# A change to a kernel

A Trainium2 kernel in raw Bass. Each change is traced through the code before it is run; then its result is given, and at the end why.

## The inputs

From the reference program:

~~~python
D_MODEL = 1024
BATCH = 1
SEQ = 512
DEPTH = 1
DEC_BATCH = 1
DEC_SEQ = 64
PAST_LEN = 256
CHUNK = 64
QBLOCK = 128
HEAD_DIM = 64
A_HEADS = 8
A_KV_HEADS = 2
IDX_HEADS = 8
IDX_DIM = 64
B_HEADS = 4
TOPK_MAX = 256
D_FF = -(-8 * D_MODEL // (3 * 256)) * 256
ROPE_THETA = 10000.0
EPS = 1e-6
A_WIDTH = A_HEADS * HEAD_DIM
A_KV_WIDTH = A_KV_HEADS * HEAD_DIM
IDX_Q_WIDTH = IDX_HEADS * IDX_DIM
B_QK_WIDTH = B_HEADS * 2 * HEAD_DIM
B_V_WIDTH = B_HEADS * 2 * HEAD_DIM
IN_SPLITS = (A_WIDTH, A_KV_WIDTH, A_KV_WIDTH, IDX_Q_WIDTH, IDX_DIM, IDX_HEADS,
             B_QK_WIDTH, B_QK_WIDTH, B_V_WIDTH, D_MODEL, D_MODEL)
IN_COLS = sum(IN_SPLITS)
SPLIT_POINTS = tuple(sum(IN_SPLITS[:i + 1]) for i in range(len(IN_SPLITS) - 1))
IDX_SCALE = (IDX_HEADS * IDX_DIM) ** -0.5
ATTN_SCALE = HEAD_DIM ** -0.5
kernel_name = 'hybrid_dsa_diff_stream_encoder_step'
_drawn_inputs = setup_inputs
def setup_inputs(seed: int = 0) -> dict:
    key = jax.random.key(seed)
    ks = jax.random.split(key, 32)
    D = D_MODEL
    def nrm(k, shape, scale):
        return jax.random.normal(k, shape, jnp.float32) * scale
    return {
        'x_prompt': nrm(ks[0], (BATCH, SEQ, D), 1.0),
        'x_sample': nrm(ks[1], (DEC_BATCH, DEC_SEQ, D), 1.0),
        'cache_a_k': nrm(ks[2], (DEPTH, DEC_BATCH, PAST_LEN, A_KV_HEADS, HEAD_DIM), 1.0),
        'cache_a_v': nrm(ks[3], (DEPTH, DEC_BATCH, PAST_LEN, A_KV_HEADS, HEAD_DIM), 1.0),
        'cache_idx_k': nrm(ks[4], (DEPTH, DEC_BATCH, PAST_LEN, IDX_DIM), 1.0),
        'cache_b_k': nrm(ks[5], (DEPTH, DEC_BATCH, PAST_LEN, B_HEADS, 2, HEAD_DIM), 1.0),
        'cache_b_v': nrm(ks[6], (DEPTH, DEC_BATCH, PAST_LEN, B_HEADS, 2 * HEAD_DIM), 1.0),
        'c_prompt': nrm(ks[7], (BATCH, D), 1.0),
        'c_sample': nrm(ks[8], (DEC_BATCH, D), 1.0),
        'w_ada': nrm(ks[9], (DEPTH, D, 6 * D), 0.5 * D ** -0.5),
        'b_ada': nrm(ks[10], (DEPTH, 6 * D), 0.02),
        'g_pre_mix': 1.0 + nrm(ks[11], (DEPTH, D), 0.05),
        'g_post_mix': 1.0 + nrm(ks[12], (DEPTH, D), 0.05),
        'g_pre_ffn': 1.0 + nrm(ks[13], (DEPTH, D), 0.05),
        'g_post_ffn': 1.0 + nrm(ks[14], (DEPTH, D), 0.05),
        'w_in': nrm(ks[15], (DEPTH, D, IN_COLS), D ** -0.5),
        'lam_q1': nrm(ks[16], (DEPTH, HEAD_DIM), 0.1),
        'lam_k1': nrm(ks[17], (DEPTH, HEAD_DIM), 0.1),
        'lam_q2': nrm(ks[18], (DEPTH, HEAD_DIM), 0.1),
        'lam_k2': nrm(ks[19], (DEPTH, HEAD_DIM), 0.1),
        'w_o_a': nrm(ks[20], (DEPTH, A_WIDTH, D), A_WIDTH ** -0.5),
        'w_o_b': nrm(ks[21], (DEPTH, B_V_WIDTH, D), B_V_WIDTH ** -0.5),
        'w_out': nrm(ks[22], (DEPTH, D, D), D ** -0.5),
        'w_gate': nrm(ks[23], (DEPTH, D, D_FF), D ** -0.5),
        'w_up': nrm(ks[24], (DEPTH, D, D_FF), D ** -0.5),
        'w_down': nrm(ks[25], (DEPTH, D_FF, D), D_FF ** -0.5),
    }
def setup_inputs(seed=0):
    import zlib
    import numpy as np
    out = dict(_drawn_inputs(seed))
    spreads = {}
    factors = {'g_post_mix': 3.707, 'g_pre_ffn': 2.902, 'g_post_ffn': 3.882}
    for name, (base, spread) in spreads.items():
        noise = np.random.default_rng([zlib.crc32(name.encode()), seed]).standard_normal(out[name].shape)
        drawn = base * np.exp(spread * noise) if base else spread * noise
        out[name] = __import__('jax').numpy.asarray(drawn.astype(out[name].dtype))
    for name, factor in factors.items():
        out[name] = (out[name] * factor).astype(out[name].dtype)
    return out
~~~

## The kernel

This version passes the check below. Parts that the changes do not touch are left out, as marked.

~~~python
import math
from contextlib import ExitStack
import numpy as np
import concourse.bass as bass
from concourse import mybir
F32 = mybir.dt.float32
F32R = mybir.dt.float32r
ALU = mybir.AluOpType
ACT = mybir.ActivationFunctionType
AX = mybir.AxisListType
P = 128
D = 1024
KC = D // P
NS, NP_ = 64, 512
T = NS + NP_
HALF = T // 2
# ... lines 17 to 19 left out
FF = 2816
FC = FF // P
AW, AKV, IQ, IH = 512, 128, 512, 8
BW = 512
TOPK_P, TOPK_S = min(256, NP_ // 4), min(256, (PAST + NS) // 4)
VW = AKV + BW
VWI = VW + IH
# ... lines 27 to 33 left out
FAR = 1e30
BLK_DOWN = FC // 2
KH = KC // 2
# ... lines 37 to 42 stand in the diff
NMOV = [max(n, 256) for n in NKEY]
NBLK = [-(-n // P) for n in NKEY]
VBLK = [0, 3, 3, 3, 3]
QUSE = [NS, P, P, P, P]
# ... lines 47 to 50 left out
RING, RAW, RAW0 = 3, 3, 7
RAW_A = 6
RAW_V = 7
N_ADA0, N_ADA, QW = 16, 32, 256
# ... lines 55 to 65 left out
    ch += FILL_B + FILL_A
    ch += [("wo", d) for d in range(KC)]
    return ch
# ... lines 69 to 74 stand in the diff
T_MADE = ("T1", "T3", "T2", "T4")
CH = plan()
C_OUT = len(CH)
# ... lines 78 to 80 left out
ROPES = [c for c in CH if c[0] in ("ki", "qi", "kb", "qb", "ka", "qa")]
ROPE_AT = {c: i for i, c in enumerate(ROPES)}
KTILES = [c for c in ROPES if c[0][0] == "k"]
# ... lines 84 to 134 left out
    for _ in rounds:
# ... lines 136 to 186 left out
def build(nc, a, o):
    with ExitStack() as ctx:
        base = -(-nc.sbuf_base // 64) * 64
        at = {"x": base}
        def own_hi_at(a0):
            return -(-(a0 + 2 * KC * T * 4) // 64) * 64
        def sb(name, shape, dt=F32, where=None):
            n = int(np.prod(shape[1:])) * 4
            off = where
            if where is None:
                off = at["x"]
                at["x"] += -(-n // 32) * 32
            assert off + n <= nc.sbuf_usable_end, name
            return nc.alloc_sbuf_tensor_at(name, shape, dt, offset=off), off + n
        cos, _ = sb("cos", [P, T])
        sin, _ = sb("sin", [P, T])
        off_cos, off_sin = base, base + T * 4
        off_cs = at["x"]
        cf, _ = sb("cf", [P, KC, 32])
        row, _ = sb("row", [P, QW])
        ident, _ = sb("ident", [P, P])
        ones, _ = sb("ones", [P, P])
        ada, _ = sb("ada", [P, 48, 2])
        bada, _ = sb("bada", [P, 48, 2])
        gains, _ = sb("gains", [P, 4, KC])
        gs, _ = sb("gs", [P, 2, KC, 2])
        gg, _ = sb("gg", [P, 2, KC, 2])
        ct, _ = sb("ct", [P, KC, 2])
        hmask, _ = sb("hmask", [P, 2])
        wis, _ = sb("wis", [P, 5, IH])
        lam, _ = sb("lam", [P, 3])
        eps, _ = sb("eps", [P, 1])
        nmx, _ = sb("nmx", [P, NU, 2])
        esum, _ = sb("esum", [P, NU, 2])
        rsum, _ = sb("rsum", [P, NU, 2])
        nlr, _ = sb("nlr", [P, 20])
        osq, _ = sb("osq", [P, 20])
        orms, _ = sb("orms", [P, 20])
        top8, _ = sb("top8", [P, 8])
        scratch, _ = sb("scratch", [P, 1])
        shift_g, _ = sb("shift_g", [P, 2])
        shift_u, _ = sb("shift_u", [P, 2])
        raw_off = at["x"]
        raw, _ = sb("raw", [P, RAW, 1024])
        off_whi = at["x"]
        whi, _ = sb("whi", [P, RING, 1024], F32R)
        off_wlo = at["x"]
        wlo, _ = sb("wlo", [P, RING, 1024], F32R)
        h_off = at["x"]
        hh, e1 = sb("hh", [P, KC, T], F32R)
        hl, _ = sb("hl", [P, KC, T], F32R)
# ... lines 238 to 240 left out
        A0 = at["x"]
# ... lines 242 to 245 left out
        oT, _ = sb("oT", [P, KC, T], F32, A0)
# ... lines 247 to 303 left out
        x1, _ = sb("x1", [P, KC, T], F32, A0)
        off_sq1 = -(-(off_oth + 96) // 64) * 64
        sq1, off_ymo = sb("sq1", [P, KC, T], F32, off_sq1)
        ymo, off_hf1 = sb("ymo", [P, KC, T], F32, off_ymo)
# ... lines 308 to 312 left out
        off_r1 = n
        rstd1, n = sb("rstd1", [P, T], F32, n)
        rms1, n = sb("rms1", [P, T], F32, n)
        assert n <= A1
        rstd2, _ = sb("rstd2", [P, T], F32, A1)
        own_hi, off_p1 = sb("own_hi", [P, 1024], F32R, own_hi_at(A0))
        off_own_lo = A1 + 3072
# ... lines 320 to 330 stand in the diff
        assert off_b[3] + KC * HX * 4 <= A0
        SLOT, TB, FT = 512 * 4, KH * HX * 4, T * 4
        off_sraw = A0 + KC * T * 4
        sraw, n = sb("sraw", [P, 4, 1024], F32, off_sraw)
        off_k0 = n
        assert off_k0 + SLOT <= own_hi_at(A0)
        off_k0_lo = off_p1
# ... lines 338 to 340 left out
        off_s = -(-n // 64) * 64
        ssum, off_t2 = sb("ssum", [P, 4, 512], F32, off_s)
        off_t3 = off_sq1
        assert off_t2 + TB <= off_sq1
        off_kk1 = off_t3 + 2 * TB
        assert off_kk1 + 4 * SLOT <= off_ymo
        off_k3 = off_ymo + 3 * TB
# ... lines 348 to 357 left out
        gt, _ = sb("gt", [P, T], F32, off_cos)
# ... lines 359 to 366 left out
        fl = [sb(f"fl{t}", [P, T], F32R, off_f[t])[0] for t in range(FC)]
# ... lines 368 to 370 left out
        fh = [sb(f"fh{t}", [P, T], F32R, places[t // 2][0] + t % 2 * FT)[0] for t in range(FC)]
        FH_AFTER = [places[t // 2][1] for t in range(FC)]
        BD = BLK_DOWN * P * 4
        rawd, n = sb("rawd", [P, 2, BLK_DOWN * P], F32, off_sraw)
        dhi0, n = sb("dhi0", [P, BLK_DOWN * P], F32R, n)
        assert n <= off_k0 + SLOT
        dlo0, n = sb("dlo0", [P, BLK_DOWN * P], F32R, off_kk1)
        assert n <= off_kk1 + 4 * SLOT
        dhi1, n = sb("dhi1", [P, BLK_DOWN * P], F32R, off_s)
# ... lines 380 to 389 stand in the diff
        pj = [pj4[:, 0:2, :], pj4[:, 2:4, :]]
        lg = pb("lg", [P, 2, 512])
        tb = pb("tb", [P, 512])
        pvb = pb("pvb", [P, 512])
        def sem(name):
            return ctx.enter_context(nc.semaphore(name))
        c_in, misc_in, trig_in, vcache_in = sem("c_in"), sem("misc_in"), sem("trig_in"), sem("vcache_in")
        xres_in = sem("xres_in")
        raw0_in = [sem(f"raw0_in{i}") for i in range(RAW0)]
        raw_in = [sem(f"raw_in{i}") for i in range(RAW)]
        rawa_in = [sem(f"rawa_in{i}") for i in range(RAW_A)]
        x_in = [sem(f"x_in{i}") for i in range(2)]
        down_in = [sem(f"down_in{i}") for i in range(2)]
        cache_in = [sem(f"cache_in{i}") for i in range(len(KTILES))]
# ... lines 404 to 410 stand in the diff
        w_hi = sem("w_hi")
        w_lo = sem("w_lo")
        gs_ready, xn_ready, hf_act = sem("gs_ready"), sem("xn_ready"), sem("hf_act")
# ... lines 414 to 416 left out
        down_used = sem("down_used")
        pj_full = sem("pj_full")
        pj_act = sem("pj_act")
# ... lines 420 to 423 left out
        sq_ready, rstd_ready, x1_ready = sem("sq_ready"), sem("rstd_ready"), sem("x1_ready")
# ... lines 425 to 433 left out
                                                sem("o_ready"))
        on_rms, on_ready, osq_ready = sem("on_rms"), sem("on_ready"), sem("osq_ready")
        ot_hi, ot_lo = sem("ot_hi"), sem("ot_lo")
# ... lines 437 to 444 stand in the diff
        sraw_in = [sem(f"sraw_in{i}") for i in range(4)]
        s_ready, st_hi, st_lo, st_full = sem("s_ready"), sem("st_hi"), sem("st_lo"), sem("st_full")
        t_ready, t_hi, t_lo, pads = sem("t_ready"), sem("t_hi"), sem("t_lo"), sem("pads")
# ... lines 448 to 451 left out
        d_hi, d_lo = sem("d_hi"), sem("d_lo")
        first_full, first_out, sg_ready = sem("first_full"), sem("first_out"), sem("sg_ready")
        SCHED = schedule()
        takers = []
        tile_of = {}
# ... lines 457 to 460 left out
        tile("A", "stat0")
        for s in SCHED:
            if s[0] == "end":
                tile("A", s[1])
            elif s[0] == "v":
                tile("A", ("v", s[1]))
            elif s[0] == "otr":
                tile("A" if s[2] in OT_ACT else "D", ("otr", s[2]))
        for d in range(KC):
            tile("D", ("ob", d))
            tile("D", ("oa", d))
        T_OUT = len(takers)
        takers += ["A"] * KC
        T_GU = len(takers)
# ... lines 475 to 481 stand in the diff
        def taken(n, who):
            return takers[:n + 1].count(who)
        def pj_free(pe, n):
            if n >= 2:
                who = takers[n - 2]
                pe.wait_ge(pj_act if who == "A" else pj_dve, taken(n - 2, who))
        SPANS = ((1, 0, NS), (0, NS, T))
        HALF_SPANS = (((1, 0, NS), (0, NS, HALF)), ((0, HALF, T),))
        COLS = (slice(0, HALF), slice(HALF, T))
        S_BANK = (pvb[:, 0:HALF], lg[:, 0, 0:HALF])
        def two(ap):
            return ap.rearrange("p (a b) -> p a b", a=2)
        def pj_view(n):
            return pj[n % 2][:, :, 0:HALF]
# ... lines 496 to 505 left out
        def wait_down(eng, d, k):
            if d >= 0:
                if k == 0:
                    eng.wait_ge(down_used, d + 1)
                else:
                    eng.wait_ge(pj_full, full(T_DN + d))
# ... lines 512 to 516 left out
        def wait_pair_lo(eng, i):
            wait_operand_lo(eng, i, POOL_LO[-1])
            wait_operand_lo(eng, i, N_PROD - 1)
        def wait_down_lo(eng, d, k):
            if d:
# ... lines 522 to 527 stand in the diff
            return N_PROD * i + k + 1
        def operand_free(eng, i, k):
            if i:
                eng.wait_ge(st_full, made(i - 1, k))
            elif k == 0:
                eng.wait_ge(pj_full, full(T_OUT + KC - 1))
# ... lines 534 to 564 left out
            eng.wait_ge(pj_act, taken(tile_of[c], "A"))
# ... lines 566 to 611 left out
        def _(sp):
# ... lines 613 to 688 left out
            for h in range(2):
                sp.dma_start(xres[h][:, :, :], a["xT"][:, :, COLS[h]]).then_inc(xres_in, 16)
            for c in range(C_OUT + 10, C_GU + N_STD):
                load(c)
            for i in range(N_PAIR):
                for m in range(2):
                    if i < 2:
                        sp.wait_ge(pj_full, full(T_OUT + KC - 1))
                    else:
# ... lines 698 to 703 stand in the diff
                        wait_pair_lo(sp, N_PAIR - 2 + k)
                    elif d == 1:
                        sp.wait_ge(d_lo_vec, k + 1)
# ... lines 707 to 716 stand in the diff
                sp.wait_ge(s, 16)
        @block.scalar
        def _(act):
            def hi(c):
# ... lines 721 to 723 left out
                act.activation(parts_of(c)[0], raw_of(c), ACT.Copy).then_inc(w_hi, 1)
            def hi_v(k):
                act.wait_ge(rawv_in[k % RAW_V], 16 * (k // RAW_V + 1))
                act.activation(wv_h[:, k, :], rawv[:, k % RAW_V, :], ACT.Copy).then_inc(wv_hi, 1)
            act.dma_start(ct[:, :, :], a["cT"]).then_inc(c_in, 16)
            for dst, src in ((ident, "ident"), (bada, "bada"), (gains, "gains"), (lamv, "lamv"), (hmask, "hmask")):
                act.dma_start(dst[...], a[src]).then_inc(misc_in, 16)
# ... lines 731 to 733 left out
            def rows(n):
# ... lines 735 to 737 left out
                act.activation(row[:, :], lg[:, n % 2, 0:QW], ACT.Copy).then_inc(ada_sb, 1)
            def rms(tile, dst, n):
                act.wait_ge(pj_full, full(tile))
# ... lines 741 to 743 left out
            def modulate0(kc):
# ... lines 745 to 748 left out
                for w, c0, c1 in SPANS:
                    ins = act.activation(hf0[:, kc % 3, c0:c1], xt[:, kc, c0:c1], ACT.Identity,
                                         bias=ada[:, kc, w:w + 1], scale=gs[:, 0, kc, w:w + 1])
# ... lines 752 to 793 left out
            def rope_split(c):
# ... lines 795 to 798 left out
                if name in KT_AT:
# ... lines 800 to 802 left out
                    dst = kz_of(name)
# ... lines 804 to 835 left out
            for s in SCHED:
# ... lines 837 to 872 left out
                elif s[0] == "exp":
# ... lines 874 to 880 left out
                    for m in range(2):
                        src = lg[:, m, 0:NKEY[t]] if diff else ee[:, u % 3, m, 0:NKEY[t]]
                        ins = act.activation(ee[:, u % 3, m, 0:NKEY[t]], src, ACT.Exp, bias=nmx[:, u, m:m + 1],
                                             scale=-1.0, accum_out=esum[:, u, m:m + 1])
# ... lines 885 to 906 left out
            for d in range(KC):
# ... lines 908 to 911 left out
                act.activation(mh[:, d, :], mt[:, :], ACT.Copy).then_inc(m_hi, 1)
                hi(AT[("wo", d)] + RING)
            def y_tile(n, d, sq):
                act.wait_ge(pj_full, full(n))
                act.activation(two(sq[:, d, :]), pj_view(n), ACT.Square).then_inc(ysq_ready, 1)
                gained(ymo[:, d, :], 0, n, d, 0)
                gained(ymo[:, d, :], 0, n, d, 1).then_inc(pj_act, 1)
            def gained(dst, norm, n, d, h):
                for w, c0, c1 in HALF_SPANS[h]:
                    ins = act.activation(dst[:, c0:c1], pj[n % 2][:, h, c0 - h * HALF:c1 - h * HALF], ACT.Copy,
                                         scale=gg[:, norm, d, w:w + 1])
                return ins
            def rms_half(h):
                act.activation(rms1[:, COLS[h]], S_BANK[h], ACT.Sqrt, bias=eps[:, 0:1], scale=1.0 / D).then_inc(rms_ready, 1)
            def square_free(d):
                if d >= 3:
                    act.wait_ge(acc_ready, N_SUM0 + d - 2)
# ... lines 929 to 947 stand in the diff
                ada_period(KC + d)
                y_tile(T_OUT + d, d, sq1)
                hi(C_OUT + d + RING)
            hi(C_GU + 1)
            ada_period(2 * KC - 1)
            for h in range(2):
                for d in (KC - 2, KC - 1):
                    n = T_OUT + d
                    if h:
                        act.wait_ge(pj_full, full(n))
                    else:
                        act.wait_ge(y7_full, d - KC + 3)
                    act.activation(sq1[:, d, COLS[h]], pj[n % 2][:, h, 0:HALF], ACT.Square).then_inc(ysq_ready, 1)
                    ins = gained(ymo[:, d, :], 0, n, d, h)
                    if h:
                        ins.then_inc(pj_act, 1)
# ... lines 964 to 966 left out
            act.activation(hf1[1][:, :, HALF:HALF + 2], ada[:, 3 * KC:4 * KC, :], ACT.Copy).then_inc(shift_ready, 1)
            act.wait_ge(pads, 1)
            def scaled(h, kc):
                act.wait_ge(x1_ready, h * KC // 2 + kc // 2 + 1)
                for w, c0, c1 in HALF_SPANS[h]:
                    ins = act.activation(hf1[h][:, kc, c0 - h * HALF:c1 - h * HALF], x1[:, kc, c0:c1], ACT.Copy,
                                         scale=gs[:, 1, kc, w:w + 1])
# ... lines 974 to 1037 left out
            def hi_down(d, k):
                act.wait_ge(down_in[k], 16 * (d + 1))
                if d:
                    wait_down(act, d - 1, k)
                else:
                    wait_pair_lo(act, N_PAIR - 1)
                    act.wait_ge(st_full, made(N_PAIR - 1, k))
                act.activation(dhi[k][:, :], rawd[:, k, :], ACT.Copy).then_inc(d_hi, 1)
            def f_whole(t0, t1):
                for t in range(t0, t1):
                    act.wait_ge(f_ready, t + 1)
                    act.wait_ge(st_full, made(N_PAIR - 1, FH_AFTER[t]))
                    act.activation(fh[t][:, :], fx[t][:, :], ACT.Copy).then_inc(f_hi, 1)
# ... lines 1051 to 1064 left out
            hi_down(0, 1)
            f_whole(6, 10)
            silu(N_PAIR - 1)
            f_whole(10, FC)
# ... lines 1069 to 1079 stand in the diff
            pool.memset(ones[:, :], 1.0).then_inc(consts, 1)
            pool.memset(eps[:, :], EPS).then_inc(consts, 1)
            def lo(c):
# ... lines 1083 to 1089 left out
                pool.tensor_tensor(rest, raw_of(c), whole.bitcast(F32), ALU.subtract).then_inc(w_lo, 1)
# ... lines 1091 to 1130 left out
            for i in range(N_PAIR):
                if i:
                    pool.wait_ge(st_full, made(i - 1, 5))
                for k in POOL_LO:
# ... lines 1135 to 1137 left out
                    pool.tensor_tensor(op_lo[k][:, :], src, op_hi[k][:, :].bitcast(F32), ALU.subtract).then_inc(st_lo, 1)
                if i == 0:
                    pool.memset(acc2[:, :], 0.0).then_inc(acc_zero, 1)
                    pool.wait_ge(acc_zero, 2)
            def lo_down(d, k):
# ... lines 1143 to 1145 left out
                pool.tensor_tensor(dlo[k][:, :], rawd[:, k, :], dhi[k][:, :].bitcast(F32), ALU.subtract)\
                    .then_inc(d_lo, 1)
            for d in range(KC - 1):
# ... lines 1149 to 1160 stand in the diff
            def link(ins):
                chain[0] += 1
                ins.then_inc(dve, 1)
# ... lines 1164 to 1174 left out
            def scale0(half):
                v.wait_ge(ada_done, half + 1)
                k0, k1 = 4 * half, 4 * half + 4
                for w in range(2):
                    v.scalar_tensor_tensor(out=gs[:, 0, k0:k1, w], in0=ada[:, KC + k0:KC + k1, w], scalar=1.0,
                                           in1=gains[:, 0, k0:k1], op0=ALU.add, op1=ALU.mult).then_inc(gs_ready, 1)
            def normalise(kc):
                v.tensor_tensor(xt[:, kc, :], xt[:, kc, :], rstd0[:, :], ALU.mult).then_inc(xn_ready, 1)
# ... lines 1183 to 1246 left out
            def rope_lo_part(c):
# ... lines 1248 to 1250 left out
                if name in KT_AT:
                    dst = kz_of(name)
# ... lines 1253 to 1266 left out
            for s in SCHED:
# ... lines 1268 to 1315 left out
                elif s[0] == "qk":
# ... lines 1317 to 1324 left out
                    else:
                        v.wait_ge(tr_ready, sets_before(u - 2))
                        m_ = mb[:, MBOFF[t]:MBOFF[t] + n]
                        for m in range(2):
                            ins = v.tensor_tensor_reduce(out=ee[:, u % 3, m, 0:n], in0=lg[:, m, 0:n], in1=m_, scale=1.0,
                                                         scalar=FAR, op0=ALU.add, op1=ALU.min,
                                                         accum_out=nmx[:, u, m:m + 1])
# ... lines 1332 to 1405 left out
            def product(h, i):
                r2 = rstd1[:, COLS[h]].unsqueeze(1).to_broadcast([P, 2, HALF])
                y2 = ymo[:, 2 * i:2 * i + 2, COLS[h]]
                v.tensor_tensor(y2, y2, r2, ALU.mult).then_inc(yr_ready, 1)
            def residual(h, i):
                v.wait_ge(yr_ready, h * KC // 2 + i + 1)
                v.tensor_tensor(x1[:, 2 * i:2 * i + 2, COLS[h]], ymo[:, 2 * i:2 * i + 2, COLS[h]],
                                xres[h][:, 2 * i:2 * i + 2, :], ALU.add).then_inc(x1_ready, 1)
# ... lines 1414 to 1581 left out
            def down_rest(k):
                v.wait_ge(d_hi, k + 1)
                v.wait_ge(st_full, made(N_PAIR - 1, 2 if k == 0 else 1))
                v.tensor_tensor(dlo[k][:, :], rawd[:, k, :], dhi[k][:, :].bitcast(F32), ALU.subtract).then_inc(d_lo_vec, 1)
# ... lines 1586 to 1588 left out
            combine(N_PAIR - 1)
            rest_of_f(6, 8)
            down_rest(1)
            rest_of_f(8, 14)
# ... lines 1593 to 1609 stand in the diff
            def ada_chunk(k):
                n, kc = divmod(k, KC)
                if k < N_ADA0:
                    pe.wait_ge(raw0_in[k % RAW0], 16 * (k // RAW0 + 1))
# ... lines 1614 to 1700 left out
            for s in SCHED:
# ... lines 1702 to 1764 left out
                elif s[0] == "pv":
# ... lines 1766 to 1771 left out
                    for m in range(1 if diff else 2):
# ... lines 1773 to 1775 left out
                        at_ = m * P
# ... lines 1777 to 1853 left out
            for h in range(2):
                for q in range(2, 4):
# ... lines 1856 to 1862 left out
                    if h:
                        ins.then_inc(pj_full, 1)
# ... lines 1865 to 1867 left out
            def product(i, k):
                wait_operand_lo(pe, i, k)
                bank = (tb, lg[:, 0, :], lg[:, 1, :], pj4[:, 1, :], pj4[:, 2, :], pj4[:, 0, :], pvb)[k]
# ... lines 1871 to 1874 left out
                elif k == 3:
                    pe.wait_ge(pj_dve, taken(T_GU + N_STD - 1, "D"))
                name = PRODUCTS[k][1]
                if i == 0 and name in T_ORDER:
                    pe.wait_ge(t_lo, T_ORDER.index(name) + 1)
                for b in range(KH):
                    for j, (w, x) in enumerate(((op_hi, 0), (op_hi, 1), (op_lo, 0))):
                        ins = mm(bank[:, 0:HX], w[k][:, b * P:(b + 1) * P], moving[name][x][:, b, :],
                                 start=(b == 0 and j == 0), stop=(b == KH - 1 and j == 2))
                ins.then_inc(st_full, 1)
            for i in range(N_PAIR):
# ... lines 1886 to 1905 stand in the diff
                    wait_down_lo(pe, d, k)
                    for b in range(BLK_DOWN):
                        kc = BLK_DOWN * k + b
# ... lines 1909 to 1932 stand in the diff
    pe.matmul(dst, qh[:, q], kt[:, 0, m, k], start=True, stop=False)
    pe.matmul(dst, ql[:, q], kt[:, 0, m, k], start=False, stop=False)
    return pe.matmul(dst, qh[:, q], kt[:, 1, m, k], start=False, stop=True)
# ... lines 1936 to 1945 left out
IN_CHUNKS = ([(("ki", 0), pair(C_KI, C_KI))]
# ... lines 1947 to 1955 left out
def kernel(**inputs):
# ... lines 1957 to 1965 left out
    w_in = x["w_in"][0]
    ws = [chunk(w_in[:, cols]) for _, cols in IN_CHUNKS]
    rows_a = [r for j in range(4) for b in (j, j + 4) for r in range(b * HD, (b + 1) * HD)]
    w_o = _np.concatenate([x["w_o_a"][0][rows_a], x["w_o_b"][0]], axis=0)
    ws += [chunk(w_o[:, d * P:(d + 1) * P]) for d in range(KC)]
    ws += [chunk(x["w_out"][0][:, d * P:(d + 1) * P]) for d in range(KC)]
    for i in range(FC):
        ws += [chunk(x[n][0][:, i * P:(i + 1) * P]) for n in ("w_gate", "w_up")]
# ... lines 1974 to 1979 stand in the diff
    pos = _np.concatenate([PAST + _np.arange(NS), _np.arange(NP_)]).astype(_np.float32)
    half = HD // 2
    inv = (1.0 / (_np.float32(10000.0) ** (_np.arange(half, dtype=_np.float32) / _np.float32(half)))).astype(_np.float32)
    ang = (pos[None, :] * inv[:, None]).astype(_np.float32)
# ... lines 1984 to 1987 left out
    for name, j in KTILES:
        a_, b_ = ck[name] if name in ck else [x["cache_b_k"][0, 0, :, j, m] for m in range(2)]
        both = _np.concatenate([a_, b_], axis=1).T
# ... lines 1991 to 1997 stand in the diff
        "gains": _np.stack([columns(x[n][0]) for n in ("g_pre_mix", "g_post_mix", "g_pre_ffn", "g_post_ffn")], axis=1),
        "lamv": _np.broadcast_to(_np.stack([x[n][0] for n in ("lam_q1", "lam_q2", "lam_k1", "lam_k2")])[None], (P, 4, HD)),
        "hmask": _np.stack([own == 0, own == 1], axis=1).astype(_np.float32),
        "cos": _np.tile(cos, (4, 1)), "sin": _np.concatenate([-sin, -sin, sin, sin], axis=0),
        "ident": _np.eye(P, dtype=_np.float32),
        "cache_k": _np.stack(caches), "cache_v": cv.reshape(2, P, VW).transpose(1, 0, 2),
    }
    arrays = {k: _np.ascontiguousarray(v) for k, v in arrays.items()}
# ... lines 2006 to 2016 stand in the diff
    vs = r["out_v_s"]
    kb = _np.stack([k[KT_AT[("kb", h)]] for h in range(4)], axis=1)
    res = [y[NS:].reshape(1, NP_, D), y[:NS].reshape(1, NS, D)]
# ... lines 2020 to 2024 left out
    return tuple(_np.ascontiguousarray(t) for t in res)
~~~

## The check

Each version is built for the chip and then run in the instruction-level simulator with its race detector on. The run must end, and the outputs must be finite and agree with the reference within bounds. A version can fail by a data race, a semaphore race, a deadlock, NaN or inf, wrong values, a read of memory that it has not written, or a refusal by the build. The simulator fills memory that was never written with NaN and refuses most reads of bytes that still belong to an earlier tile.

## Change 1, to the kernel above

~~~diff
--- before.py
+++ after.py
@@ -37,6 +37,8 @@
 N_STD = 4
 N_PAIR = FC - N_STD // 2
 HX = HALF + 2
+NT = P
+NA = T - NT
 QCOL = [0] + [NS + P * i for i in range(4)]
 KCOL = [0] + [PAST + NS] * 4
 NKEY = [PAST + NS, P, 2 * P, 3 * P, 4 * P]
@@ -69,6 +71,10 @@
 PRODUCTS = (("A11", "B11"), ("S2", "T2"), ("A12", "B21"), ("S1", "T1"), ("S3", "T3"), ("A22", "T4"), ("S4", "B22"))
 POOL_LO = (3, 4, 5)
 HI_FIRST = (0, 3, 4, 5, 1, 2, 6)
+STEP_AFTER = (2, 3, 4, 5, 6, 8, 9, 10, 12, 13)
+N_EARLY = len(STEP_AFTER)
+STEP_SLOT = [j % 3 for j in range(N_EARLY)] + [1, 2, 0, 3, 4, 5, 1, 2, 0, 3, 4, 5]
+STEP_POOL = (15, 17, 19, 21)
 SUMS = ("S1", "S2", "S3", "S4")
 N_PROD = len(PRODUCTS)
 T_ORDER = ("T2", "T1", "T3", "T4")
@@ -320,11 +326,9 @@
         own_lo, n = sb("own_lo", [P, 1024], F32R, off_own_lo)
         assert n <= nc.sbuf_usable_end
         acc1, _ = sb("acc1", [P, T], F32, off_cos)
-        acc2, _ = sb("acc2", [P, T], F32, off_cs + 64)
+        acc2, _ = sb("acc2", [P, NA], F32, off_cs + 64)
         ft, _ = sb("ft", [P, T], F32, off_cos)
         sg, _ = sb("sg", [P, T], F32, off_sin)
-        rms3, _ = sb("rms3", [P, T], F32, off_cos)
-        rstd3, _ = sb("rstd3", [P, T], F32, off_sin)
         off_b = [h_off, h_off + KC * HX * 4, off_l2, off_l2 + KC * HX * 4]
         hh2 = [sb(f"hh2_{h}", [P, KC, HX], F32R, off_b[h])[0] for h in range(2)]
         hl2 = [sb(f"hl2_{h}", [P, KC, HX], F32R, off_b[2 + h])[0] for h in range(2)]
@@ -380,10 +384,27 @@
         dlo1, n = sb("dlo1", [P, BLK_DOWN * P], F32R, n)
         assert n <= off_t2 + TB
         dhi, dlo = [dhi0, dhi1], [dlo0, dlo1]
-        off_y = [raw_off, raw_off + 2 * FT, off_b[1] + TB, off_b[3] + TB]
-        ymix = [sb(f"ymix{i}", [P, 2, T], F32, off_y[i])[0] for i in range(KC // 2)]
-        sq2 = [sb(f"sq2_{i}", [P, T], F32, at_)[0] for i, at_ in enumerate((own_hi_at(A0), off_k0_lo + SLOT, off_k3))]
+        off_y = [raw_off, raw_off + 2 * NA * 4, off_b[1] + TB, off_b[3] + TB]
+        ymix = [sb(f"ymix{i}", [P, 2, NA], F32, off_y[i])[0] for i in range(KC // 2)]
+        ROW = D * 4
+        off_e = off_sraw + 3 * BD
+        off_sq = (off_e + 2 * ROW, off_s + 2 * BD, off_kk1 + BD)
+        assert off_sq[0] + NA * 4 <= off_s and off_sq[1] + NA * 4 <= off_t3 and off_sq[2] + NA * 4 <= off_ymo
+        sq2 = [sb(f"sq2_{i}", [P, NA], F32, off_sq[i])[0] for i in range(3)]
+        rms3, _ = sb("rms3", [P, NA], F32, off_sq[0])
+        off_step = [(raw_off + 4 * NA * 4, off_r1 + 2 * FT), (off_k3, off_cos), (off_e, off_e + ROW),
+                    (off_sraw, off_sraw + ROW), (off_sraw + 2 * ROW, off_sraw + 3 * ROW), (off_s, off_s + ROW)]
+        assert off_step[0][0] + ROW <= off_whi and off_step[0][1] + ROW <= off_own_lo and off_k3 + ROW <= off_hf1
+        assert off_cos + ROW <= off_cs + 64 and off_step[4][1] + ROW <= off_e and off_s + 2 * ROW <= off_s + 2 * BD
+        wt_raw = [sb(f"wt_raw{s}", [P, D], F32, at_[0])[0] for s, at_ in enumerate(off_step)]
+        wt_lo = [sb(f"wt_lo{s}", [P, D], F32R, at_[0])[0] for s, at_ in enumerate(off_step)]
+        wt_hi = [sb(f"wt_hi{s}", [P, D], F32R, at_[1])[0] for s, at_ in enumerate(off_step)]
+        gT, _ = sb("gT", [P, D], F32, off_kk1)
+        ytok, _ = sb("ytok", [P, D], F32, off_step[1][0])
+        junk, _ = sb("junk", [P, 512], F32, off_step[1][1])
+        tstat = top8
         g_raw = nc.dram_tensor("g_raw", (KC, P, 2, T), F32, kind="Internal").ap()
+        g_row = nc.dram_tensor("g_row", (1, P, KC), F32, kind="Internal").ap()
         def pb(name, shape):
             return ctx.enter_context(nc.psum_tensor(name, shape, F32))
         pj4 = pb("pj", [P, 4, 512])
@@ -404,7 +425,6 @@
         k_out = [sem(f"k_out{i}") for i in range(len(KTILES))]
         vp_out, vs_out = sem("vp_out"), sem("vs_out")
         y_out = sem("y_out")
-        y_base = sem("y_base")
         g_out = [sem(f"g_out{i}") for i in range(2)]
         g_in = [sem(f"g_in{i}") for i in range(2)]
         gate_ready = sem("gate_ready")
@@ -437,8 +457,12 @@
         m_ready, m_hi, m_lo = sem("m_ready"), sem("m_hi"), sem("m_lo")
         ysq_ready, acc_ready, acc_zero = sem("ysq_ready"), sem("acc_ready"), sem("acc_zero")
         yr_ready = sem("yr_ready")
-        last_full, last_out = sem("last_full"), sem("last_out")
-        stat3_full, rms3_ready, yr3_ready = sem("stat3_full"), sem("rms3_ready"), sem("yr3_ready")
+        step_hi, step_lo, step_used = sem("step_hi"), sem("step_lo"), sem("step_used")
+        g_row_in = sem("g_row_in")
+        xt_full, xt_out = sem("xt_full"), sem("xt_out")
+        tok_full, tok_sq, tok_y = sem("tok_full"), sem("tok_sq"), sem("tok_y")
+        stat3_full, rms3_ready, yr3_ready, x2_ready = (sem("stat3_full"), sem("rms3_ready"), sem("yr3_ready"),
+                                                       sem("x2_ready"))
         gg_ready = sem("gg_ready")
         f_ready, f_hi, f_lo = sem("f_ready"), sem("f_hi"), sem("f_lo")
         y7_full, stat_full, rms_ready, shift_ready = sem("y7_full"), sem("stat_full"), sem("rms_ready"), sem("shift_ready")
@@ -475,7 +499,6 @@
         takers += ["D"] * N_STD
         T_DN = len(takers)
         takers += ["A"] * KC
-        tile_of["stat3"] = len(takers); takers.append("A")
         N_SUM0 = (KC - 1) + (KC - 2)
         def full(n):
             return n + 1
@@ -522,6 +545,32 @@
                 eng.wait_ge(d_lo, 2 * (d - 1) + k + 1)
             else:
                 eng.wait_ge(d_lo_vec, k + 1)
+        def step_free(eng, j):
+            s = STEP_SLOT[j]
+            last = [m for m in range(j) if STEP_SLOT[m] == s]
+            if last:
+                eng.wait_ge(step_used, last[-1] + 1)
+            elif s < 3:
+                eng.wait_ge(st_full, made(N_PAIR - 1, N_PROD - 1))
+                eng.wait_ge(f_ready, FC)
+            else:
+                eng.wait_ge(d_lo, 2 * (KC - 1))
+                if s == 4:
+                    eng.wait_ge(down_used, KC)
+                elif s == 5:
+                    eng.wait_ge(pj_full, full(T_DN + KC - 1))
+        def step_rest(eng, j):
+            s = STEP_SLOT[j]
+            eng.wait_ge(step_hi, j + 1)
+            return eng.tensor_tensor(wt_lo[s][:, :], wt_raw[s][:, :], wt_hi[s][:, :].bitcast(F32), ALU.subtract)
+        def step_raw_there(eng, j):
+            s = STEP_SLOT[j]
+            eng.wait_ge(raw0_in[s], 16 * (len(range(s, N_ADA0, RAW0)) + STEP_SLOT[:j].count(s) + 1))
+        def wait_step_lo(eng, j):
+            if j in STEP_POOL:
+                eng.wait_ge(d_lo, 2 * (KC - 1) + STEP_POOL.index(j) + 1)
+            else:
+                eng.wait_ge(step_lo, sum(m not in STEP_POOL for m in range(j + 1)))
         def whole(i, k):
             return N_PROD * i + (HI_FIRST.index(k) if i == 0 else k) + 1
         def made(i, k):
@@ -698,6 +747,10 @@
                         wait_pair_lo(sp, i - 2)
                     sp.dma_start(sraw[:, 2 * (i % 2) + m, :], a["w_s"][S_OUT + KC + N_STD + 2 * i + m])\
                       .then_inc(sraw_in[2 * (i % 2) + m], 16)
+            def load_step(j):
+                s = STEP_SLOT[j]
+                step_free(sp, j)
+                sp.dma_start(wt_raw[s][:, :], a["w_t"][j]).then_inc(raw0_in[s], 16)
             for d in range(KC):
                 for k in range(2):
                     if d == 0:
@@ -707,10 +760,24 @@
                     else:
                         sp.wait_ge(d_lo, 2 * (d - 2) + k + 1)
                     sp.dma_start(rawd[:, k, :], a["w_d"][2 * d + k]).then_inc(down_in[k], 16)
-                if d == 2:
-                    for kc in range(KC):
-                        sp.dma_start(o["yT"][kc], x1[:, kc, :]).then_inc(y_base, 16)
-            sp.wait_ge(y_out, 16 * 2 * (KC // 2))
+                    for j in range(N_EARLY):
+                        if STEP_AFTER[j] + 1 == 2 * d + k:
+                            load_step(j)
+            for j in range(N_EARLY, FC):
+                load_step(j)
+                if STEP_SLOT[j] == 4 and j < N_EARLY + 6:
+                    sp.wait_ge(xt_out, 3)
+                    sp.dma_start(g_row[0], orms[:, 0:KC]).then_inc(g_row_in, 16)
+                    sp.wait_ge(g_row_in, 16)
+                    sp.dma_start(gT[:, :], g_row.rearrange("o p k -> o (p k)").to_broadcast([P, D])).then_inc(g_row_in, 16)
+            for i in range(KC // 2):
+                sp.wait_ge(x2_ready, i + 1)
+                for kc in (2 * i, 2 * i + 1):
+                    sp.dma_start(o["yT"][kc], x1[:, kc, 0:NA]).then_inc(y_out, 16)
+            for n in range(2):
+                sp.wait_ge(x2_ready, KC // 2 + n + 1)
+                sp.dma_start(o["y_tok"][:, n * 512:(n + 1) * 512], ytok[:, n * 512:(n + 1) * 512]).then_inc(y_out, 16)
+            sp.wait_ge(y_out, 16 * (KC + 2))
             sp.wait_ge(vp_out, 16)
             sp.wait_ge(vs_out, 16)
             for s in k_out:
@@ -929,19 +996,16 @@
             def f_tile(n, d):
                 act.wait_ge(pj_full, full(n))
                 square_free(d)
-                act.activation(two(sq2[d % 3][:, :]), pj_view(n), ACT.Square).then_inc(ysq_ready, 1)
-                dst = ymix[d // 2][:, d % 2, :]
-                gained(dst, 1, n, d, 0)
-                gained(dst, 1, n, d, 1).then_inc(pj_act, 1)
-            def last_tile(n, d, h):
-                act.wait_ge(last_full, h + 1)
-                square_free(d)
-                act.activation(sq2[d % 3][:, h * HALF:(h + 1) * HALF], pj[n % 2][:, h, 0:HALF], ACT.Square)\
-                   .then_inc(ysq_ready, 1)
-                gained(ymix[d // 2][:, d % 2, :], 1, n, d, h).then_inc(last_out, 1)
-                act.wait_ge(stat3_full, h + 1)
-                act.activation(rms3[:, h * HALF:(h + 1) * HALF], pj[tile_of["stat3"] % 2][:, h, 0:HALF], ACT.Sqrt,
-                               bias=eps[:, 0:1], scale=1.0 / D).then_inc(rms3_ready, 1)
+                act.activation(sq2[d % 3][:, :], pj[n % 2][:, 0, 0:NA], ACT.Square).then_inc(ysq_ready, 1)
+                for w, c0, c1 in ((1, 0, NS), (0, NS, NA)):
+                    ins = act.activation(ymix[d // 2][:, d % 2, c0:c1], pj[n % 2][:, 0, c0:c1], ACT.Copy,
+                                         scale=gg[:, 1, d, w:w + 1])
+                ins.then_inc(pj_act, 1)
+            def step_whole(j):
+                s = STEP_SLOT[j]
+                step_raw_there(act, j)
+                step_free(act, j)
+                act.activation(wt_hi[s][:, :], wt_raw[s][:, :], ACT.Copy).then_inc(step_hi, 1)
             act.activation(scratch[:, 0:1], eps[:, 0:1], ACT.Sqrt)
             act.wait_ge(gg_ready, 2)
             for d in range(KC - 2):
@@ -1069,11 +1133,33 @@
             act.activation(scratch[:, 0:1], eps[:, 0:1], ACT.Sqrt)
             act.wait_ge(gg_ready, 4)
             for d in range(KC - 1):
-                hi_down(d + 1, 0)
-                hi_down(d + 1, 1)
-                f_tile(T_DN + d, d)
-            for h in range(2):
-                last_tile(T_DN + KC - 1, KC - 1, h)
+                for k in range(2):
+                    hi_down(d + 1, k)
+                    if k:
+                        f_tile(T_DN + d, d)
+                    for j in range(N_EARLY):
+                        if STEP_AFTER[j] + 1 == 2 * d + 2 + k:
+                            step_whole(j)
+                if d == 2:
+                    act.wait_ge(xt_full, 1)
+                    for i, bank in enumerate((tb, pvb)):
+                        act.activation(x1[:, KH * i:KH * i + KH, NA:T], bank[:, :].rearrange("t (k p) -> t k p", k=KH), ACT.Copy)\
+                           .then_inc(xt_out, 1)
+                    act.activation(orms[:, 0:KC], gg[:, 1, :, 0], ACT.Copy).then_inc(xt_out, 1)
+            for j in range(N_EARLY, N_EARLY + 5):
+                step_whole(j)
+            f_tile(T_DN + KC - 1, KC - 1)
+            act.wait_ge(stat3_full, 1)
+            act.activation(rms3[:, :], tb[:, 0:NA], ACT.Sqrt, bias=eps[:, 0:1], scale=1.0 / D).then_inc(rms3_ready, 1)
+            for j in range(N_EARLY + 5, FC):
+                step_whole(j)
+            for n in range(2):
+                act.wait_ge(tok_full, n + 1)
+                if n:
+                    act.wait_ge(tok_sq, 1)
+                act.activation(junk[:, :], lg[:, n, :], ACT.Square, accum_out=tstat[:, n:n + 1]).then_inc(tok_sq, 1)
+            act.wait_ge(tok_y, 2)
+            act.activation(tstat[:, 3:4], tstat[:, 2:3], ACT.Sqrt, bias=eps[:, 0:1], scale=1.0 / D).then_inc(rms3_ready, 1)
         @block.gpsimd
         def _(pool):
             pool.memset(cf[:, :, :], 0.0).then_inc(consts, 1)
@@ -1149,12 +1235,8 @@
                 lo_down(d + 1, 0)
                 lo_down(d + 1, 1)
                 squares(1, d, acc2, sq2[d % 3][:, :])
-            pool.wait_ge(y_base, 16 * KC)
-            for h in range(2):
-                for i in range(KC // 2):
-                    pool.wait_ge(yr3_ready, KC // 2 * h + i + 1)
-                    pool.dma_start(o["yT"][2 * i:2 * i + 2, :, COLS[h]].rearrange("k p t -> p k t"), ymix[i][:, :, COLS[h]],
-                                   accum_op=ALU.add).then_inc(y_out, 16)
+            for j in STEP_POOL:
+                step_rest(pool, j).then_inc(d_lo, 1)
         @block.vector
         def _(v):
             chain = [0]
@@ -1593,17 +1675,48 @@
             v.wait_ge(up_ready, N_PAIR)
             f_made(FC - 1, gt, up)
             rest_of_f(14, FC)
-            v.wait_ge(pj_act, taken(T_DN + KC - 2, "A"))
-            for h in range(2):
-                c0, c1 = h * HALF, (h + 1) * HALF
-                v.wait_ge(rms3_ready, h + 1)
-                v.reciprocal(rstd3[:, c0:c1], rms3[:, c0:c1]).then_inc(rstd_ready, 1)
-                v.wait_ge(rstd_ready, 6 + h)
-                v.wait_ge(last_out, h + 1)
-                r2 = rstd3[:, c0:c1].unsqueeze(1).to_broadcast([P, 2, HALF])
-                for i in range(KC // 2):
-                    y2 = ymix[i][:, :, c0:c1]
-                    v.tensor_tensor(y2, y2, r2, ALU.mult).then_inc(yr3_ready, 1)
+            def low(j):
+                step_rest(v, j).then_inc(step_lo, 1)
+            def scaled_y(i):
+                r2 = pvb[:, 0:NA].unsqueeze(1).to_broadcast([P, 2, NA])
+                v.tensor_tensor(ymix[i][:, :, :], ymix[i][:, :, :], r2, ALU.mult).then_inc(yr3_ready, 1)
+            def residual(i):
+                x2 = x1[:, 2 * i:2 * i + 2, 0:NA]
+                v.wait_ge(yr3_ready, i + 1)
+                v.tensor_tensor(x2, ymix[i][:, :, :], x2, ALU.add).then_inc(x2_ready, 1)
+            for j in range(N_EARLY + 5):
+                low(j)
+            v.wait_ge(rms3_ready, 1)
+            v.wait_ge(xt_out, 2)
+            v.reciprocal(pvb[:, 0:NA], rms3[:, :]).then_inc(rstd_ready, 1)
+            v.wait_ge(rstd_ready, 6)
+            v.wait_ge(pj_act, taken(T_DN + KC - 1, "A"))
+            low(16)
+            scaled_y(0)
+            scaled_y(1)
+            low(18)
+            residual(0)
+            scaled_y(2)
+            residual(1)
+            low(20)
+            scaled_y(3)
+            residual(2)
+            residual(3)
+            v.wait_ge(g_row_in, 32)
+            for n in range(2):
+                v.wait_ge(tok_sq, n + 1)
+                if n:
+                    v.tensor_tensor(tstat[:, 2:3], tstat[:, 0:1], tstat[:, 1:2], ALU.add).then_inc(tok_y, 1)
+                v.tensor_tensor(ytok[:, n * 512:(n + 1) * 512], lg[:, n, :], gT[:, n * 512:(n + 1) * 512], ALU.mult)\
+                 .then_inc(tok_y, 1)
+            v.wait_ge(rms3_ready, 2)
+            v.reciprocal(tstat[:, 4:5], tstat[:, 3:4]).then_inc(rstd_ready, 1)
+            v.wait_ge(rstd_ready, 7)
+            v.wait_ge(tok_y, 3)
+            for n in range(2):
+                y = ytok[:, n * 512:(n + 1) * 512].rearrange("t (p k) -> t p k", k=KC)
+                x = x1[:, :, NA + n * NT // 2:NA + (n + 1) * NT // 2].rearrange("t k p -> t p k")
+                v.scalar_tensor_tensor(y, y, tstat[:, 4:5], x, ALU.mult, ALU.add).then_inc(x2_ready, 1)
         @block.tensor
         def _(pe):
             mm = pe.matmul
@@ -1886,20 +1999,28 @@
                 for k in range(N_PROD):
                     product(i, k)
             pe.wait_ge(c21_c22, N_PAIR)
-            def down_block(tile, k, b, h):
-                kc = BLK_DOWN * k + b
-                for w, x in ((dhi, fh), (dhi, fl), (dlo, fh)):
-                    ins = mm(pj[tile % 2][:, h, 0:HALF], w[k][:, b * P:(b + 1) * P], x[kc][:, h * HALF:(h + 1) * HALF],
-                             start=(kc == 0 and w is dhi and x is fh), stop=(kc == FC - 1 and w is dlo))
-                return ins
-            def stat3(h):
+            def step(j):
+                s = STEP_SLOT[j]
+                pe.wait_ge(step_hi, j + 1)
+                wait_step_lo(pe, j)
+                pairs = ((fh, wt_hi), (fh, wt_lo), (fl, wt_hi))
+                order = ([(p_, n) for n in range(2) for p_ in range(3)] if j == FC - 1 else
+                         [(p_, n) for p_ in range(3) for n in range(2)])
+                for p_, n in order:
+                    x, w = pairs[p_]
+                    ins = mm(lg[:, n, :], x[j][:, NA:T], w[s][:, n * 512:(n + 1) * 512], start=(j == 0 and p_ == 0),
+                             stop=(j == FC - 1 and p_ == 2))
+                    if j == FC - 1 and p_ == 2:
+                        ins.then_inc(tok_full, 1)
+                if j < FC - 1:
+                    ins.then_inc(step_used, 1)
+            def stat3():
                 for i, (x, sem_, n) in enumerate(((acc2[:, :], acc_ready, N_SUM0 + KC - 1),
-                                                  (sq2[(KC - 1) % 3][:, :], ysq_ready, 2 * KC + 2 + h))):
+                                                  (sq2[(KC - 1) % 3][:, :], ysq_ready, 2 * KC + 2))):
                     pe.wait_ge(sem_, n)
-                    ins = mm(pj[tile_of["stat3"] % 2][:, h, 0:HALF], ones[:, :], x[:, h * HALF:(h + 1) * HALF],
-                             start=(i == 0), stop=(i == 1))
+                    ins = mm(tb[:, 0:NA], ones[:, :], x, start=(i == 0), stop=(i == 1))
                 ins.then_inc(stat3_full, 1)
-            for d in range(KC - 1):
+            for d in range(KC):
                 tile = T_DN + d
                 pj_free(pe, tile)
                 for k in range(2):
@@ -1909,24 +2030,24 @@
                         if d == 0:
                             pe.wait_ge(f_lo, kc + 1)
                         for w, x in ((dhi, fh), (dhi, fl), (dlo, fh)):
-                            for h in range(2):
-                                ins = mm(pj[tile % 2][:, h, 0:HALF], w[k][:, b * P:(b + 1) * P],
-                                         x[kc][:, h * HALF:(h + 1) * HALF],
-                                         start=(kc == 0 and w is dhi and x is fh), stop=(kc == FC - 1 and w is dlo))
+                            ins = mm(pj[tile % 2][:, 0, 0:NA], w[k][:, b * P:(b + 1) * P], x[kc][:, 0:NA],
+                                     start=(kc == 0 and w is dhi and x is fh), stop=(kc == FC - 1 and w is dlo))
                     ins.then_inc(pj_full if k else down_used, 1)
-            tile = T_DN + KC - 1
-            pj_free(pe, tile)
-            for h in range(2):
-                for k in range(2):
-                    if h == 0:
-                        wait_down_lo(pe, KC - 1, k)
-                    for b in range(BLK_DOWN):
-                        ins = down_block(tile, k, b, h)
-                        if h == 1 and (k, b) == (0, 4):
-                            pj_free(pe, tile_of["stat3"])
-                            stat3(0)
-                ins.then_inc(last_full, 1)
-            stat3(1)
+                    for j in range(N_EARLY):
+                        if STEP_AFTER[j] == 2 * d + k:
+                            if j == 0:
+                                pe.wait_ge(f_ready, FC)
+                            step(j)
+                if d == 1:
+                    for kc in range(KC):
+                        bank = (tb, pvb)[kc // KH]
+                        ins = pe.transpose(bank[:, kc % KH * P:(kc % KH + 1) * P], x1[:, kc, NA:T], ident[:, :])
+                    ins.then_inc(xt_full, 1)
+            for j in range(N_EARLY, FC):
+                step(j)
+                if j == N_EARLY:
+                    pe.wait_ge(xt_out, 2)
+                    stat3()
 def logits(pe, dst, qh, ql, kt, m, t):
     n = NMOV[t]
     q, k = slice(QCOL[t], QCOL[t] + P), slice(KCOL[t], KCOL[t] + n)
@@ -1974,6 +2095,8 @@
     v_cols = [*range(C_VA, C_VA + AKV), *range(C_VB, C_VB + BW), *range(C_WI, C_WI + IH)]
     w_d = _np.stack([chunk(x["w_down"][0][k * BLK_DOWN * P:(k + 1) * BLK_DOWN * P, d * P:(d + 1) * P])
                      for d in range(KC) for k in range(2)])
+    token_cols = _np.arange(D).reshape(KC, P).T.reshape(-1)
+    w_t = x["w_down"][0][:, token_cols].reshape(FC, P, D)
     w_ada = _np.stack([_np.concatenate([x["w_ada"][0][kc * P:(kc + 1) * P, g * P:g * P + QW] for g in cols], axis=1)
                        for cols in ADA_SETS for kc in range(KC)])
     tokens = _np.concatenate([x["x_sample"][0], x["x_prompt"][0]], axis=0)
@@ -1991,7 +2114,7 @@
         caches.append(both[pair(0, HD)])
     cv = _np.concatenate([x["cache_a_v"][0, 0].reshape(PAST, AKV), x["cache_b_v"][0, 0].reshape(PAST, BW)], axis=1)
     arrays = {
-        "w_s": _np.stack(ws), "w_v": w_in[:, v_cols].reshape(KC, P, VWI), "w_ada": w_ada, "w_d": w_d,
+        "w_s": _np.stack(ws), "w_v": w_in[:, v_cols].reshape(KC, P, VWI), "w_ada": w_ada, "w_d": w_d, "w_t": w_t,
         "xT": tokens.T.reshape(KC, P, T).transpose(1, 0, 2),
         "cT": _np.stack([columns(x["c_prompt"][0]), columns(x["c_sample"][0])], axis=2),
         "bada": _np.stack([columns(x["b_ada"][0])] * 2, axis=2),
@@ -2006,11 +2129,11 @@
     nc = _bacc.Bacc("TRN2", target_bir_lowering=False, num_devices=1)
     a = {k: nc.dram_tensor("in_" + k, v.shape, _mybir.dt.from_np(v.dtype), kind="ExternalInput").ap()
          for k, v in arrays.items()}
-    outs = {"yT": (KC, P, T), "kT": (len(KTILES), P, T), "v_p": (P, 4, VW), "v_s": (NS, VW)}
+    outs = {"yT": (KC, P, NA), "y_tok": (NT, D), "kT": (len(KTILES), P, T), "v_p": (P, 4, VW), "v_s": (NS, VW)}
     o = {k: nc.dram_tensor("out_" + k, s, F32, kind="ExternalOutput").ap() for k, s in outs.items()}
     build(nc, a, o)
     r = _run(nc, [{"in_" + k: v for k, v in arrays.items()}], core_ids=[0]).results[0]
-    y = r["out_yT"].reshape(D, T).T
+    y = _np.concatenate([r["out_yT"].reshape(D, NA).T, r["out_y_tok"][:, _np.argsort(token_cols)]], axis=0)
     back = _np.argsort(pair(0, HD))
     k = r["out_kT"][:, back].transpose(0, 2, 1)
     vp = r["out_v_p"].transpose(1, 0, 2).reshape(NP_, VW)
~~~

### Trace

1. The diff, hunk by hunk.
 - Constants: NT=128, NA=T-NT=448; STEP_AFTER (10 entries), STEP_SLOT (10+12=22=FC), STEP_POOL (15,17,19,21).
 - SBUF: acc2, ymix and sq2 shrink to NA columns; rms3 moves; wt_raw, wt_lo, wt_hi (6 slots), gT, ytok, junk and tstat=top8 are new; g_row is a new DRAM tensor.
 - Semaphores: y_base, last_full and last_out go; step_hi, step_lo, step_used, g_row_in, xt_*, tok_*, x2_ready come. The takers entry for stat3 goes.
 - Helpers step_free, step_rest, step_raw_there, wait_step_lo.
 - SP: load_step, g_row round trip, new stores. ACT: f_tile, step_whole, transposed-residual copies, tail. Pool: four step_rest calls replace the accumulating DMAs. DVE: low, scaled_y, residual, tail. PE: step, stat3 into tb, the whole-width down loop, transposes.
 - Host: w_t, y_tok, reassembly.

2. Slots. STEP_SLOT for j=0..21 is 0,1,2,0,1,2,0,1,2,0,1,2,0,3,4,5,1,2,0,3,4,5. `load_step(j)` waits `step_used >= last+1`. For j=3 the last is 0, so step_used>=1. For j=10 (slot 1) the last is 7: step_used>=8. For j=21 (slot 5) the last is 15: 16. PE increments step_used once per step for j<21, in PE order, so the value names the step. Raw reuse closes, since step_used of m means hi, lo and matmul of m are done.

3. Does raw0_in count properly? `len(range(s, 16, 7))` is 3 for s=0 and 1, 2 for s=2..5. Earlier use was chunk k at raw0_in[k%7] with threshold 16*(k//7+1), which matches. The j=3 wait is 16*(3+1+1)=80, and the load of j=3 follows step_used>=1, so loads on one semaphore never overlap. It closes.

4. Could SP order deadlock with PE? STEP_AFTER+1 gives loads after rawd index 2d+k = 3,4,5,6,7,9,10,11,13,14. PE does step j after index 2,3,4,5,6,8,9,10,12,13. Load j=3 (index 6) needs step_used 1, produced by PE after block 2. SP's rawd wait for d>=2 is d_lo >= 2(d-2)+k+1, two tiles back, so block 6 loads once lo of block 4 is done. PE step 0 after block 2 needs step_hi 1: ACT runs step_whole(0) after the index-3 hi_down, which waits for block 1 of tile 0 (`wait_down(act, 0, 1)`, pj_full of tile 0). That precedes block 2 in PE. Block 4's hi waits down_used 2, which is PE block 2, before step 0. ACT at index 3 also runs f_tile(T_DN), already full. Step_whole(0) follows and PE step 0 gets it. ACT index 4 then waits block 2; fine.

5. Middle: j=5, PE after block 8. ACT step_whole(5) is at index 9: hi_down(4,1) waits PE block 7; f_tile d=3 waits tile 3, block 7. Good. At d==2 in ACT (indices 6, 7), after step_whole(4), `xt_full` is set by PE after d==1, before block 4. Good. j=9, PE after block 13, ACT at index 14 waits block 12. Good.

6. DVE low(j) runs in order, each waiting step_hi; lows 0..14 need step_hi up to 15. ACT does j=10..14 before f_tile of the last tile. Step 10 needs slot 1 with step_used>=8 (PE after block 10), 11 needs 9 (block 12), 12 needs 10 (block 13, slot 0 last j=9). Slot 3 needs d_lo>=14; slot 4 adds down_used>=8 (block 14). All precede the end of PE block 15. PE then runs step(10), `xt_out>=2`, stat3. stat3 needs acc_ready N_SUM0+7 and ysq_ready 2KC+2, both given by f_tile's eight increments (18 total: prior 2KC+2=18?).

7. Correct that count. The old code waited 2*KC+2+h with one increment from each of seven f_tiles and one per half of the last. First norm: six y_tile increments plus 4 halves makes 10. Then 7 f_tiles give 17 and the last gives 18 = 2*8+2. It agrees.

8. Pool lows 15,17,19,21 wait step_hi 16, 18, 20, 22; Pool squares first finish d=0..6. ACT step 15 comes after the rms3 Sqrt. ACT 16 (slot 1, last 10) needs step_used 11; 18 (slot 0, last 12) 13; 19 (slot 3, last 13) 14; 20: 15; 21 (last 15): 16. PE step 15 needs Pool's d_lo 15, given after step_hi 16. PE step 16 needs step_lo of m not in STEP_POOL up to 16: 16 values; DVE low(16) follows waits rms3_ready>=1 and pj_act, both supplied earlier by ACT. No cycle.

9. d_lo's shared threshold: SP's slot 3–5 wait d_lo>=14 is met only by the lo_downs, Pool being FIFO. Later values 15..18 come in Pool order. Closed.

10. PSUM. `lg` holds step sums from j=0; who else reads lg by then? product k=1,2 use lg, and `c21_c22 >= N_PAIR` plus DVE's combine precede; step(0) waits f_ready FC, covering DVE's f work. lg banks hold 512 fp32, pj bank 448 columns. tb and pvb: transposes occur after d==1, also behind that f_ready? Step 0 is after block 2, while transposes follow block 3, so after f_ready. ACT's copies read tb and pvb, and xt_out 2 gates DVE's reciprocal into pvb and stat3 into tb. DVE writes pvb while nothing else touches it. start flags: each bank's step has start only at j=0, n=0 and n=1 being different banks.
 Transposes pack four into one bank; each start clears bits only, as the Trainium skill's PSUM page says, and nothing accumulates.

11. x1 columns NA:T are read by PE transposes, then ACT overwrites `x1[:, KH*i.., NA:T]` after xt_full, on the last transpose. PE completes in order, so all eight have read. Token layout: x1[t, kc, NA+p] is the residual at feature kc*128+p. token_cols maps column p*8+k to feature k*128+p; `"t (p k) -> t p k"` and `"t k p -> t p k"` agree; half n covers p in [64n,64n+64). gT: orms[p,k] copied from gg[:,1,k,0], row index p*8+k. Prompt index w=0, and the last 128 columns are prompt. Good.

12. SP's g_row placement: `STEP_SLOT[j]==4 and j < 16` is j=14. xt_out>=3 is early. gT lies at off_kk1, 4096 bytes; dlo0 also starts at off_kk1 for BD=5632 bytes. dlo0's last reader is PE block 14 (k=0, d=7). Load j=14 waited down_used 8, which is that block. sq2[2] at off_kk1+BD is disjoint. Good. DRAM g_row write then read is separated by g_row_in 16.

13. Slot memory. Slot 3 is rawd (off_sraw, 8192 of 11264 bytes): d_lo 14 means all Pool lows done, tile 0's rest was DVE's; ACT's hi precedes by d_hi. Slot 4 is off_sraw+8192 to +16384; rawd ends at 11264, dhi0 to 16896. dhi0's reader done by down_used 8; off_e=16896. Slot 5 at off_s is dhi1 (5632 bytes): 8192 bytes reach into dlo1; pj_full of the last tile covers it. sq2[0] at off_e+8192 and rms3 share: rms3 is written by ACT when sq2[0] was last used at d=6; stat3 waited acc_ready for that, so ordered. Slot 2 at off_e in fresh space.
 Slot 0 hi at off_r1+2*FT and slot 1 hi at off_cos: acc1, ft, gt lie there, covered by f_ready FC; slot 1 raw at off_k3 is former pair operand space, covered by st_full.

14. Does ymix[0] at raw_off overlap slot 0 raw, at raw_off+4*NA*4? ymix0 and ymix1 take 2*NA*4 each, ending exactly there. raw is 12288 bytes from raw_off, 7168+4096=11264, inside.

15. ytok is slot 1 raw/lo, junk slot 1 hi. Last slot-1 use is j=16, PE step 16. ACT's junk write waits tok_full 1, after it in PE order. DVE's ytok waits tok_sq. ACT's second junk write waits tok_sq 1, its own first. The DVE reads lg n after ACT's Square of bank n, and ACT's square of bank 1 versus DVE on bank 0 are different banks. tstat col 2 read waits tok_sq 2, and ACT Sqrt waits `tok_y >= 2`.

16. tok_y: can two increments other than the sum's meet that wait? DVE order is mult n=0 (1), add (2), mult n=1 (3). Value 2 needs the first two in strict order; DVE is FIFO, so 2 means the add. DVE waits 3 before the final op; x2_ready 5 and 6 follow residual's 4. top8's earlier users are long finished. tstat[:,4:5] read follows rstd_ready 7; rstd_ready 6 matches the old count.

17. Residuals: scaled_y(i) reads pvb after rstd_ready 6 and ymix after pj_act. yr3_ready i+1 matches scaled order 0,1,2,3. x1[0:NA] is written by DVE alone; ACT's column writes are disjoint, and the final x1 read is behind xt_out 2. ymix[2], [3] at off_b upper halves keep their old place.

18. fh and fl column reads `x[j][:, NA:T]` at steps: fh and fl of j must be complete; step(0) follows tile 0, which waited f_lo 22. Do fh places overlap the slots? Places are left out, but sq2 moved into space between asserts, and slot 0's hi sits at A-region off_r1+2*FT below off_own_lo, where rstd2 at A1 runs: rstd2's last read is in `combine(N_PAIR - 1)`, ahead of the last `f_made`, so the f_ready FC wait in step_free covers it. The fh bases in lines 366 to 370 cannot be checked here. PE, ACT, DVE and Pool operands are legal: Pool touches SBUF only, DVE takes one PSUM input, fp32 writes to PSUM.

19. Forecast: the counts and orders tested hold. The riskiest access is the reuse of off_s for slot 5, closed by `eng.wait_ge(pj_full, full(T_DN + KC - 1))`. Left open is overlap with the unseen fh, fl places, the candidate for a race. A pass is the more likely end.

Verdict before the run: it passes the check (chance of passing: 71 in 100).

### Result

The version passed the check. It also gave the right result on a Trainium2 chip.

## Why change 1 passed

A near version failed with a data race:

~~~text
PsumBankConflict: PSUM bank conflict (core 0): Activation READ(lg) and the earlier DVE READ(lg) both use PSUM bank 4, partitions 0-31, and nothing orders them: the earlier instruction is DVE instruction #1053 and engine Activation is only synchronized with DVE instructions through #1049.
Prior Instruction I-5848 : DVE TensorTensor wait:S[tok_full]>=1 out=[dt.float32@ytok_270_set:[[1024, 128], [1, 512]]] in=[dt.float32@lg_set:[[1024, 128], [1, 512]], dt.float32@gT_269_set:[[1024, 128], [1, 512]]] op=AluOpType.mult  update:S[tok_y]++1
[cut]
~~~

From that version to this one:

~~~diff
--- before.py
+++ after.py
@@ -1159,5 +1159,5 @@
                     act.wait_ge(tok_sq, 1)
                 act.activation(junk[:, :], lg[:, n, :], ACT.Square, accum_out=tstat[:, n:n + 1]).then_inc(tok_sq, 1)
-            act.wait_ge(tok_y, 3)
+            act.wait_ge(tok_y, 2)
             act.activation(tstat[:, 3:4], tstat[:, 2:3], ACT.Sqrt, bias=eps[:, 0:1], scale=1.0 / D).then_inc(rms3_ready, 1)
         @block.gpsimd
@@ -1705,13 +1705,13 @@
             v.wait_ge(g_row_in, 32)
             for n in range(2):
-                v.wait_ge(tok_full, n + 1)
+                v.wait_ge(tok_sq, n + 1)
+                if n:
+                    v.tensor_tensor(tstat[:, 2:3], tstat[:, 0:1], tstat[:, 1:2], ALU.add).then_inc(tok_y, 1)
                 v.tensor_tensor(ytok[:, n * 512:(n + 1) * 512], lg[:, n, :], gT[:, n * 512:(n + 1) * 512], ALU.mult)\
                  .then_inc(tok_y, 1)
-            v.wait_ge(tok_sq, 2)
-            v.tensor_tensor(tstat[:, 2:3], tstat[:, 0:1], tstat[:, 1:2], ALU.add).then_inc(tok_y, 1)
             v.wait_ge(rms3_ready, 2)
             v.reciprocal(tstat[:, 4:5], tstat[:, 3:4]).then_inc(rstd_ready, 1)
             v.wait_ge(rstd_ready, 7)
-            v.wait_ge(tok_y, 2)
+            v.wait_ge(tok_y, 3)
             for n in range(2):
                 y = ytok[:, n * 512:(n + 1) * 512].rearrange("t (p k) -> t p k", k=KC)
~~~

The easiest place to break is the tail, where ScalarE and VectorE both read the step sums in `lg`. Each iteration has one bank, and two reads of one bank conflict as a read and a write would. The Trainium skill's PSUM page counts ScalarE read against VectorE read among the `PSUM_COLLISION` pairs, and the message applies the same rule.

In the near version VectorE's multiply waited, for `lg`, only on `tok_full`, the event that also releases ScalarE's Square. The message shows that multiply with `wait:S[tok_full]>=1`, on bank 4, partitions 0-31, against an Activation read of `lg`, with nothing between. The Square into `junk` is the likely Activation side, since the message does not name it.

Here `v.wait_ge(tok_sq, n + 1)` makes the multiply of bank n follow the Square of bank n. While VectorE multiplies bank 0, ScalarE can only be in bank 1, and the second multiply needs `tok_sq` at 2.

The counts on `tok_y` were moved with it. The order is multiply, sum, multiply, so ScalarE's Sqrt waits 2 for the sum, and the last operation waits 3 for both multiplies. The near version on a chip: not run.

The trace in hindsight. The forecast was right. Step 15 decided it: DVE reads bank n after ACT's Square of it. Step 16 counts `tok_y` correctly.

Step 4 is false at "two tiles back": block 6 is in tile 3 and block 4 in tile 2, so `2 * (d - 2) + k + 1` names the low part of the tile just before, as the step's own example shows.

Step 6 is false: "both given by f_tile's eight increments". `f_tile` raises only `ysq_ready` and `pj_act`; `acc_ready` needs seven more, matching Pool's seven `squares` calls.

Step 13 is false: "Slot 2 at off_e in fresh space". It covers bytes 16896 to 25088 past `off_sraw`, over `own_hi` from about 18432 and the tail of the slot at `off_k0`. `step_free` has `st_full` and `f_ready` waits for it.

Step 15 is false at "tstat col 2 read waits tok_sq 2": the sum reads columns 0 and 1.

Step 18's doubt about unprinted `fh`, `fl` places is settled for the simulator by the pass.

To carry over. When a change makes ScalarE and VectorE both read a matmul result from one PSUM bank, check that one engine's read waits for the other's completion, since a shared wait on the matmul orders neither; when an increment is moved, recount each wait on its semaphore.
